# A change to a kernel

A Trainium2 kernel in Tile for eight cores. Each change is traced through the code before it is run; then its result is given, and at the end why.

## The inputs

From the reference program:

~~~python
D_MODEL = 1024
BATCH = 1
SEQ = 1024
DEPTH = 1
CHUNK = 64
N_MIXERS = 2
D_FF = 2816
N_Q_HEADS = 16
N_KV_HEADS = 4
HEAD_DIM = 64
GQA_GROUP = N_Q_HEADS // N_KV_HEADS
Q_DIM = N_Q_HEADS * HEAD_DIM
KV_DIM = N_KV_HEADS * HEAD_DIM
QKV_DIM = Q_DIM + 2 * KV_DIM
WINDOW = 128
WINDOW_CHUNKS = WINDOW // CHUNK
N_PREV_CHUNKS = WINDOW_CHUNKS - 1
KEY_SPAN = WINDOW_CHUNKS * CHUNK
EXPAND = 2
D_INNER = EXPAND * D_MODEL
SSM_HEAD_DIM = 64
SSM_HEADS = D_INNER // SSM_HEAD_DIM
SSM_GROUPS = 8
HEADS_PER_GROUP = SSM_HEADS // SSM_GROUPS
D_STATE = 128
CONV_WIDTH = 4
CONV_DIM = D_INNER + 2 * SSM_GROUPS * D_STATE
IN_PROJ_DIM = D_INNER + CONV_DIM + SSM_HEADS
DT_MIN = 0.001
DT_MAX = 0.1
NORM_EPS = 1e-6
kernel_name = "hybrid_swa_sink_mamba2_macaron"
~~~

The reference program's inputs, by name, type and shape, before any split over the cores:

~~~text
x: bfloat16 [1, 1024, 1024]
ffn1_norm: bfloat16 [1, 1024]
ffn1_w_gate: bfloat16 [1, 1024, 2816]
ffn1_w_up: bfloat16 [1, 1024, 2816]
ffn1_w_down: bfloat16 [1, 2816, 1024]
mix_norm: bfloat16 [1, 1024]
ffn2_norm: bfloat16 [1, 1024]
ffn2_w_gate: bfloat16 [1, 1024, 2816]
ffn2_w_up: bfloat16 [1, 1024, 2816]
ffn2_w_down: bfloat16 [1, 2816, 1024]
attn_w_qkv: bfloat16 [1, 1024, 1536]
attn_b_qkv: bfloat16 [1, 1536]
attn_sinks: bfloat16 [1, 16]
attn_w_o: bfloat16 [1, 1024, 1024]
attn_b_o: bfloat16 [1, 1024]
ssm_w_in: bfloat16 [0, 1024, 6176]
ssm_conv_w: bfloat16 [0, 4, 4096]
ssm_conv_b: bfloat16 [0, 4096]
ssm_dt_bias: bfloat16 [0, 32]
ssm_a_log: bfloat16 [0, 32]
ssm_d: bfloat16 [0, 32]
ssm_norm: bfloat16 [0, 2048]
ssm_w_out: bfloat16 [0, 2048, 1024]
final_norm: bfloat16 [1024]
~~~

## The kernel

This version passes the check below.

~~~python
import numpy as np
import concourse.bass as bass
from concourse import mybir
from concourse.libnrt import (
    PhysicalAddress,
    get_dma_mask_from_physical,
    logical_to_physical_core_id,
)
F32 = mybir.dt.float32
F16 = mybir.dt.float16
BF16 = mybir.dt.bfloat16
ALU = mybir.AluOpType
ACTF = mybir.ActivationFunctionType
AX = mybir.AxisListType
POOL = mybir.EngineType.Pool
ORDERED = {POOL, mybir.EngineType.SP, mybir.EngineType.PE, mybir.EngineType.DVE, mybir.EngineType.Activation}
P = 128
D = 1024
KT = 8
FS = 1408
CH = [256, 384, 384, 384]
CH0 = [0, 256, 640, 1024]
ASCALE = 1.0 / 16.0
def input_shard_spec():
    return {
        "ffn1_w_gate": (None, None, "hbm"),
        "ffn1_w_up": (None, None, "hbm"),
        "ffn1_w_down": (None, "hbm", None),
        "ffn2_w_gate": (None, None, "hbm"),
        "ffn2_w_up": (None, None, "hbm"),
        "ffn2_w_down": (None, "hbm", None),
        "attn_w_o": (None, "hbm", None),
        "attn_sinks": (None, "hbm"),
    }
def kernel(tc, ins, outs):
    nc = tc.nc
    out = outs[0]
    first_np = np.ones((8, P, 3), np.float32)
    first_np[:, :, 1] = 0.0
    first_np[0:2, :, 0] = 0.0
    first_np[0:2, :, 1] = 1.0
    first_np[0:2, 0:64, 2] = 0.5
    first_dram = nc.inline_tensor(first_np, name="first_chunk")
    ident_dram = nc.inline_tensor(np.eye(P, dtype=np.float16), name="ident16")
    from contextlib import ExitStack
    with ExitStack() as es:
        cst = es.enter_context(tc.sbuf_pool(name="cst", bufs=1))
        wp = es.enter_context(tc.sbuf_pool(name="wp", bufs=1))
        ap = es.enter_context(tc.sbuf_pool(name="ap", bufs=1))
        sp = es.enter_context(tc.sbuf_pool(name="sp", bufs=2))
        sgp = es.enter_context(tc.sbuf_pool(name="sgp", bufs=4))
        acc = es.enter_context(tc.psum_pool(name="acc", bufs=6))
        yps = es.enter_context(tc.psum_pool(name="yps", bufs=1))
        es.enter_context(tc.manual_schedule(engines=ORDERED))
        ident = cst.tile([P, P], F16, name="ident")
        rows1 = cst.tile([8, P], BF16, name="rows1")
        stream = []
        def after(d, other, reason):
            tc.add_manual_dep(
                d.ins, other.ins.name, mybir.DependencyInfo(mybir.DependencyClass.Sync, mybir.DependencyReason.DATA), reason=reason
            )
        def wload(dst, src, depth=3, gate=None):
            d = nc.sync.dma_start(out=dst, in_=src)
            if len(stream) >= depth:
                after(d, stream[-depth], "short weight queue")
            if gate is not None:
                after(d, gate, "the exchange goes first")
            stream.append(d)
        pids = [nc.scalar.partition_id()]
        x_sb = [ap.tile([P, D], BF16, name=f"x{b}") for b in range(2)]
        def load_x(b, sl):
            q, pid = (nc.scalar, nc.sync)[b], pids[b]
            q.dma_start(out=x_sb[b][:, sl], in_=ins["x"][0][bass.ds((pid // 2) * P + b * 512, P), sl])
        H = [slice(0, 512), slice(512, 1024)]
        for sl in H:
            load_x(0, sl)
        nc.scalar.preload_act_table(ACTF.Exp)
        def load_gu(n, c, depth=3):
            wg = wp.tile([P, KT, CH[c]], BF16, name=f"wg_{n}_{c}", tag=f"wg{c}")
            wu = wp.tile([P, KT, CH[c]], BF16, name=f"wu_{n}_{c}", tag=f"wu{c}")
            ks = 4 if c == 0 else 2
            for k in range(0, KT, ks):
                for t, s in ((wg, "gate"), (wu, "up")):
                    src = ins[f"ffn{n}_w_{s}"][0].rearrange("(k p) f -> p k f", p=P)
                    wload(t[:, k : k + ks, :], src[:, k : k + ks, CH0[c] : CH0[c] + CH[c]], depth)
                    if n == 1 and c == 0 and k == 0 and s == "gate":
                        nc.sync.dma_start(out=ident[:], in_=ident_dram[:])
                        nc.sync.dma_start(out=rows1[:], in_=ins["ffn1_norm"][0].rearrange("(k p) -> k p", p=P))
                        pids.append(nc.sync.partition_id())
                if n == 1 and c == 0 and k == 0:
                    load_x(1, slice(0, 1024))
            return wg, wu
        def load_wd(n, depth=3):
            tiles = [wp.tile([P, 2 if f < 10 else 1, D], BF16, name=f"wd_{n}_{f}", tag=f"wd{f}") for f in range(0, 11, 2)]
            src = ins[f"ffn{n}_w_down"][0].rearrange("(k p) d -> p k d", p=P)
            for sl in H:
                for i, t in enumerate(tiles):
                    wload(t[:, :, sl], src[:, 2 * i : min(2 * i + 2, 11), sl], depth)
            return [tiles[f // 2][:, f % 2, :] for f in range(11)]
        gu1 = [load_gu(1, c, 5) for c in range(4)]
        wd1 = load_wd(1, 5)
        hb_s = pids[1] % 2
        wqkv = ins["attn_w_qkv"][0].rearrange("(k p) f -> p k f", p=P)
        wk = wp.tile([P, KT, P], BF16, name="wk")
        wv = wp.tile([P, KT, P], BF16, name="wv")
        wq = wp.tile([P, KT, 512], BF16, name="wq")
        wo = wp.tile([P, 4, D], BF16, name="wo")
        boB = cst.tile([P, D], BF16, name="boB")
        fnB = cst.tile([P, D], BF16, name="fnB")
        for k in (0, 4):
            wload(wv[:, k : k + 4, :], wqkv[:, k : k + 4, bass.ds(hb_s * 128 + 1280, 128)])
        def load_attn(gate):
            for k in (0, 4):
                wload(wk[:, k : k + 4, :], wqkv[:, k : k + 4, bass.ds(hb_s * 128 + 1024, 128)], gate=None if k else gate)
            for k in range(0, 8, 2):
                wload(wq[:, k : k + 2, :], wqkv[:, k : k + 2, bass.ds(hb_s * 512, 512)])
            wload(boB[:], ins["attn_b_o"][:, :].to_broadcast([P, D]))
            wosrc = ins["attn_w_o"][0].rearrange("(k p) d -> p k d", p=P)
            for k in range(4):
                wload(wo[:, k, :], wosrc[:, k, :])
        def load_ffn2():
            gu = [load_gu(2, c) for c in range(4)]
            wd = load_wd(2)
            wload(fnB[:], ins["final_norm"][None, :].to_broadcast([P, D]))
            return gu, wd
        warm_w = cst.tile([P, 512], BF16, name="warm_w")
        nc.vector.memset(warm_w[:], 0.0)
        def keep_warm(n):
            wps = acc.tile([P, 512], F32, name="wps", tag="acc")
            for i in range(n):
                nc.tensor.matmul(wps[:], warm_w[:, 0:P], warm_w[:], start=True, stop=True)
        keep_warm(5)
        ident_b = cst.tile([P, P], BF16, name="ident_b")
        nc.vector.tensor_copy(ident_b[:], ident[:])
        mhalf = cst.tile([P, 1], F32, name="mhalf")
        nc.vector.memset(mhalf[:], -0.5)
        cols = cst.tile([P, 32], F32, name="cols")
        cols1 = cst.tile([P, 8], F32, name="cols1")
        cols_ps = acc.tile([P, 32], BF16, name="cols_ps", tag="acc")
        nc.tensor.transpose(cols_ps[:, 0:8], rows1[:], ident_b[0:8, 0:8])
        nc.vector.tensor_copy(cols1[:], cols_ps[:, 0:8])
        keep_warm(8)
        rows = cst.tile([32, P], BF16, name="rows")
        bvB = cst.tile([P, P], BF16, name="bvB")
        sinkB = cst.tile([P, 8], BF16, name="sinkB")
        first = cst.tile([P, 3], F32, name="first")
        k_own = cst.tile([P, 2, 64], F16, name="k_own")
        nsink = cst.tile([P, 8], F32, name="nsink")
        sinkf = cst.tile([P, 8], F32, name="sinkf")
        def load_consts():
            pid_g = nc.gpsimd.partition_id()
            hb_g = pid_g % 2
            bq = ins["attn_b_qkv"]
            nc.gpsimd.memset(rows[:], 0.0)
            nc.gpsimd.dma_start(out=rows[8:16, :], in_=ins["mix_norm"][0].rearrange("(k p) -> k p", p=P))
            nc.gpsimd.dma_start(out=rows[16:24, :], in_=ins["ffn2_norm"][0].rearrange("(k p) -> k p", p=P))
            nc.gpsimd.dma_start(out=rows[0:4, :], in_=bq[0][bass.ds(hb_g * 512, 512)].rearrange("(k p) -> k p", p=P))
            nc.gpsimd.dma_start(out=rows[4:5, :], in_=bq[:, bass.ds(hb_g * 128 + 1024, 128)])
            nc.gpsimd.dma_start(out=bvB[:], in_=bq[:, bass.ds(hb_g * 128 + 1280, 128)].to_broadcast([P, P]))
            nc.gpsimd.dma_start(out=sinkB[:], in_=ins["attn_sinks"][:, :].to_broadcast([P, 8]))
            nc.gpsimd.dma_start(out=first[:], in_=first_dram[bass.ds(pid_g, 1), :, :].rearrange("o p c -> (o p) c"))
        def prep_consts():
            cps = acc.tile([P, 32], BF16, name="cps", tag="acc")
            nc.tensor.transpose(cps[:, 0:24], rows[0:24, :], ident_b[0:24, 0:24])
            nc.vector.tensor_copy(cols[:, 0:24], cps[:, 0:24])
            nc.vector.tensor_scalar(nsink[:], sinkB[:], -1.0, None, op0=ALU.mult)
            nc.vector.tensor_copy(sinkf[:], sinkB[:])
        def sumsq(x_t, halves=((0, 512), (512, 512))):
            ss = sp.tile([P, 2], F32, name="ss", tag="ss")
            for i, (a, n) in enumerate(halves):
                junk = sp.tile([P, n], F16, name="junk", tag="junk")
                nc.scalar.activation(junk[:], x_t[:, a : a + n], ACTF.Square, scale=1.0 / 32.0, accum_out=ss[:, i : i + 1])
            return ss
        def rstd_of(ss, n, before_last=None):
            r = sp.tile([P, 1], F32, name="rstd", tag="rstd")
            nc.gpsimd.tensor_scalar(ss[:, 0:1], ss[:, 0:1], 1e-6, None, op0=ALU.add)
            for i in range(1, n):
                if i == n - 1 and before_last is not None:
                    before_last()
                nc.gpsimd.tensor_tensor(ss[:, 0:1], ss[:, 0:1], ss[:, i : i + 1], op=ALU.add)
            nc.gpsimd.tensor_tensor(r[:], ss[:, 0:1], mhalf[:], op=ALU.pow)
            return r
        KORD = [5, 0, 1, 6, 2, 3, 4, 7]
        def normalize(x_t, r):
            hn = sp.tile([P, D], F16, name="hn", tag="hn")
            nc.vector.tensor_scalar(hn[:, 0:640], x_t[:, 0:640], r[:], None, op0=ALU.mult)
            nc.scalar.activation(hn[:, 640:1024], x_t[:, 640:1024], ACTF.Copy, scale=r[:])
            return hn
        def to_T(hn, wc, widx, dst):
            for a, n in ((0, 2), (2, 3), (5, 3)):
                tp = acc.tile([P, n, P], F16, name="tp", tag="acc")
                for k in range(n):
                    nc.tensor.transpose(tp[:, k, :], hn[:, (a + k) * P : (a + k + 1) * P], ident[:])
                if a < 5:
                    nc.vector.tensor_tensor(
                        dst[:, a : a + n, :], tp[:], wc[:, widx + a : widx + a + n].unsqueeze(2).to_broadcast([P, n, P]), op=ALU.mult
                    )
                else:
                    for k in range(n):
                        nc.scalar.activation(dst[:, a + k, :], tp[:, k, :], ACTF.Copy, scale=wc[:, widx + a + k : widx + a + k + 1])
        CI = [(c, fi) for c in range(4) for fi in range(CH[c] // P)]
        def gate_up_mm(wgu, f, hT):
            c, fi = CI[f]
            gu = acc.tile([P, 2, P], F32, name="gu", tag="acc")
            for j, w in enumerate(wgu[c]):
                for k in KORD:
                    nc.tensor.matmul(gu[:, j, :], w[:, k, fi * P : (fi + 1) * P], hT[:, k, :], start=(k == KORD[0]), stop=(k == KORD[-1]))
            return gu
        def gate_up_act(gu, f, act):
            th = sgp.tile([P, P], F32, name="th", tag="th")
            nc.scalar.activation(th[:], gu[:, 0, :], ACTF.Tanh, scale=0.5)
            vv = sgp.tile([P, P], F32, name="vv", tag="vv")
            nc.vector.scalar_tensor_tensor(vv[:], th[:], 1.0, gu[:, 0, :], op0=ALU.add, op1=ALU.mult)
            nc.vector.scalar_tensor_tensor(act[:, f, :], gu[:, 1, :], 0.5 * ASCALE, vv[:], op0=ALU.mult, op1=ALU.mult)
        def gate_up(wgu, f, hT, act):
            gate_up_act(gate_up_mm(wgu, f, hT), f, act)
        def new_y(own_banks=True):
            if own_banks:
                return [yps.tile([P, 512], F32, name="y0", tag="y0"), yps.tile([P, 384], F32, name="y1", tag="y1"), None]
            return [None, None, None]
        def y_tile(y, i):
            if y[i] is None:
                y[i] = acc.tile([P, PIECES[i].stop - PIECES[i].start], F32, name=f"y{i}", tag="acc")
            return y[i]
        PIECES = [slice(0, 512), slice(512, 896), slice(896, 1024)]
        def down(y, i, act, wd, fs=range(11)):
            y_tile(y, i)
            for f in fs:
                nc.tensor.matmul(y[i][:], act[:, f, :], wd[f][:, PIECES[i]], start=(f == 0), stop=(f == 10))
        class Exchange:
            def __init__(self, key, y, base, mul):
                self.key, self.y, self.base, self.mul = key, y, base, mul
                self.ys = sp.tile([P, D], F16, name="ys", tag="ys")
                self.xr = sp.tile([P, D], F32, name="xr", tag="xr")
                self.xn = ap.tile([P, D], F32, name="xn%d%d" % key, tag="x%d%d" % (key[0] % 2, key[1]))
                self.ss = sp.tile([P, 3], F32, name="ss", tag="ss")
            def evict(self, i, eng):
                sl = PIECES[i]
                if eng is nc.scalar:
                    return nc.scalar.activation(self.ys[:, sl], self.y[i][:], ACTF.Copy, scale=self.mul)
                return nc.vector.tensor_scalar(self.ys[:, sl], self.y[i][:], self.mul, None, op0=ALU.mult)
            def send(self):
                dst = yrecv[self.key]
                for arm in arms():
                    pa = phys(arm, (arm.logical % 8) ^ 1)
                    for i, sl in enumerate(PIECES):
                        cc.remote_dma(
                            dst[:, sl],
                            self.ys[:, sl],
                            remote_sem=sem_y[self.key][i],
                            pid=pa.pnc,
                            routing_id=pa.rid,
                            dma_engine_mask=mask_of(arm, pa),
                        )
            def base_add(self, i):
                sl = PIECES[i]
                nc.vector.scalar_tensor_tensor(self.xr[:, sl], self.y[i][:], self.mul, self.base[:, sl], op0=ALU.mult, op1=ALU.add)
            def base_add_pool(self, i):
                sl = PIECES[i]
                nc.gpsimd.tensor_tensor(self.xr[:, sl], self.ys[:, sl], self.base[:, sl], op=ALU.add)
            def merge(self, i):
                sl = PIECES[i]
                dst = yrecv[self.key]
                cc.wait_inc(sem_y[self.key][i], 16, acquire=[dst[:, sl]])
                nc.vector.tensor_tensor(self.xn[:, sl], dst[:, sl], self.xr[:, sl], op=ALU.add)
            def square(self, i):
                sl = PIECES[i]
                junk = sp.tile([P, 512], F16, name="junk", tag="junk")
                nc.scalar.activation(
                    junk[:, 0 : sl.stop - sl.start], self.xn[:, sl], ACTF.Square, scale=1.0 / 32.0, accum_out=self.ss[:, i : i + 1]
                )
            def first(self):
                self.evict(0, nc.scalar)
                self.base_add(0)
            def second(self, merge0=True):
                last = self.evict(1, nc.scalar)
                if merge0:
                    self.merge(0)
                self.base_add(1)
                return last
            def third(self):
                self.evict(2, nc.scalar)
                self.send()
                self.base_add(2)
            def rest(self, merge0=False):
                if merge0:
                    self.merge(0)
                self.square(0)
                for i in (1, 2):
                    self.merge(i)
                    self.square(i)
            def rstd(self, before_last=None):
                return rstd_of(self.ss, 3, before_last)
        MF = 0.5 / ASCALE
        hT1 = [ap.tile([P, KT, P], F16, name=f"hT1_{b}") for b in range(2)]
        act1 = [ap.tile([P, 11, P], F16, name=f"act1_{b}", tag=f"act{b}") for b in range(2)]
        r0 = rstd_of(sumsq(x_sb[0]), 2)
        hn0 = normalize(x_sb[0], r0)
        to_T(hn0, cols1, 0, hT1[0])
        r1 = rstd_of(sumsq(x_sb[1]), 2)
        gate_up(gu1, 0, hT1[0], act1[0])
        hn1 = normalize(x_sb[1], r1)
        gate_up(gu1, 1, hT1[0], act1[0])
        to_T(hn1, cols1, 0, hT1[1])
        load_consts()
        yrecv = {(s, b): ap.tile([P, D], F16, name=f"yr_{s}_{b}") for s in (1, 2, 3) for b in range(2)}
        hx_recv = [ap.tile([P, 2, P], F16, name=f"hx_recv{b}") for b in range(2)]
        hx_send = [ap.tile([P, 2, P], F16, name=f"hx_send{b}") for b in range(2)]
        gath = [ap.tile([P, 3, D], (BF16, F16)[b], name=f"gath{b}") for b in range(2)]
        gath_r = ap.tile([P, 3], F32, name="gath_r")
        for b in range(2):
            nc.gpsimd.memset(hx_send[b][0:64, 1, :], 0.0)
            nc.gpsimd.memset(gath[b][:], 0.0)
        nc.gpsimd.memset(gath_r[:], 0.0)
        cc = es.enter_context(
            tc.collective(
                replica_groups=[list(range(8))],
                shared_outs=[t[:] for t in yrecv.values()] + [h[:] for h in hx_recv] + [g[:] for g in gath] + [gath_r[:]],
                sems=24,
            )
        )
        sem_y = {k: cc.sems[3 * i : 3 * i + 3] for i, k in enumerate(yrecv)}
        sem_h = cc.sems[18:20]
        sem_g = [[cc.sems[20]] * 3, cc.sems[21:24]]
        def phys(arm, r):
            base = arm.logical - arm.logical % 8
            return PhysicalAddress.from_phys(logical_to_physical_core_id(base + r, arm.node_id_4, trn_type="TRN2"))
        def mask_of(arm, pa):
            return get_dma_mask_from_physical(arm.pa.phys, pa.phys)
        def mask8(arm, pa):
            m = mask_of(arm, pa)
            return sum(1 << i for i in [i for i in range(16) if m >> i & 1][:8])
        def arms():
            return tc.SwitchCoreId([POOL], n=512)
        def halo_send(b):
            for arm in arms():
                rk = arm.logical % 8
                pa = phys(arm, (rk + 2) % 8)
                m = mask8(arm, pa)
                if rk < 6:
                    cc.remote_dma(hx_recv[b][:], hx_send[b][:], remote_sem=sem_h[b], pid=pa.pnc, routing_id=pa.rid, dma_engine_mask=m)
                elif b == 0:
                    for o in range(2):
                        cc.remote_dma(hx_recv[o][:], hx_send[0][:], remote_sem=sem_h[o], pid=pa.pnc, routing_id=pa.rid, dma_engine_mask=m)
        qT = [ap.tile([P, 4, P], F16, name=f"qT{b}") for b in range(2)]
        kT = [ap.tile([P, 2, 192], F16, name=f"kT{b}") for b in range(2)]
        vP = [[ap.tile([P, P], F16, name=f"vP{b}{i}") for i in range(2)] for b in range(2)]
        hT2 = [ap.tile([P, KT, P], F16, name=f"hT2_{b}") for b in range(2)]
        def kv(b):
            h = hT2[b]
            kp = acc.tile([P, P], F32, name="kp", tag="acc")
            vp = acc.tile([P, P], F32, name="vp", tag="acc")
            for k in KORD:
                nc.tensor.matmul(kp[:], wk[:, k, :], h[:, k, :], start=(k == KORD[0]), stop=(k == KORD[-1]))
            for k in KORD:
                nc.tensor.matmul(vp[:], h[:, k, :], wv[:, k, :], start=(k == KORD[0]), stop=(k == KORD[-1]))
            lo, hi = slice(0, 64), slice(64, 128)
            nc.scalar.activation(kT[b][lo, 0, 64:192], kp[lo, :], ACTF.Identity, bias=cols[lo, 4:5])
            nc.scalar.activation(kT[b][hi, 1, 64:192], kp[hi, :], ACTF.Identity, bias=cols[hi, 4:5])
            nc.vector.tensor_copy(kT[b][hi, 0, 64:192], kT[b][lo, 0, 64:192])
            nc.vector.tensor_copy(kT[b][lo, 1, 64:192], kT[b][hi, 1, 64:192])
            nc.vector.tensor_copy(hx_send[b][:, 0, :].rearrange("p (v t) -> p v t", v=2), kT[b][:, :, 128:192])
            nc.vector.tensor_tensor(hx_send[b][64:128, 1, :], vp[64:128, :], bvB[64:128, :], op=ALU.add)
            halo_send(b)
            return vp
        def v_pairs(b, vp):
            if b == 0:
                nc.vector.tensor_scalar(k_own[:], kT[b][:, :, 64:128], first[:, 1:2], None, op0=ALU.mult)
            nc.vector.tensor_tensor(vP[b][1][:], vp[:], bvB[:], op=ALU.add)
            nc.vector.tensor_tensor(vP[b][0][64:128, :], vp[0:64, :], bvB[0:64, :], op=ALU.add)
        def q_proj(b, split=True, before_last=None):
            h = hT2[b]
            for jp in range(2):
                qp = acc.tile([P, 2, P], F32, name="qp", tag="acc")
                for j in range(2):
                    if jp + j == 2 and before_last is not None:
                        before_last()
                    for k in KORD:
                        nc.tensor.matmul(
                            qp[:, j, :], wq[:, k, (2 * jp + j) * P : (2 * jp + j + 1) * P], h[:, k, :], start=(k == KORD[0]), stop=(k == KORD[-1])
                        )
                for j in (2 * jp, 2 * jp + 1):
                    if jp == 0 or not split:
                        nc.scalar.activation(qT[b][:, j, :], qp[:, j - 2 * jp, :], ACTF.Identity, bias=cols[:, j : j + 1])
                    else:
                        nc.vector.tensor_scalar(qT[b][:, j, :], qp[:, j - 2, :], cols[:, j : j + 1], None, op0=ALU.add)
        def halo_in(b):
            cc.wait_inc(sem_h[b], 8, acquire=[hx_recv[b][:]])
            hk = hx_recv[b][:, 0, :].rearrange("p (v t) -> p v t", v=2)
            if b == 0:
                nc.vector.scalar_tensor_tensor(kT[b][:, :, 0:64], hk, first[:, 0:1], k_own[:], op0=ALU.mult, op1=ALU.add)
                nc.vector.tensor_scalar(vP[b][0][0:64, :], hx_recv[b][64:128, 1, :], first[64:128, 0:1], None, op0=ALU.mult)
            else:
                nc.vector.tensor_copy(kT[b][:, :, 0:64], hk)
                nc.vector.tensor_copy(vP[b][0][0:64, :], hx_recv[b][64:128, 1, :])
        def scores(b, e):
            sc = acc.tile([P, 4, P], F32, name=f"sc{e}", tag="acc")
            rs = slice(e * 64, e * 64 + 64)
            for i in (1, 0):
                for jj in range(4):
                    nc.tensor.matmul(
                        sc[i * 64 : i * 64 + 64, jj, :],
                        qT[b][rs, jj, i * 64 : i * 64 + 64],
                        kT[b][rs, jj // 2, i * 64 : i * 64 + P],
                        start=True,
                        stop=True,
                    )
            return sc
        def softmax_tiles():
            pr = sp.tile([P, 2, 4, P], F16, name="pr", tag="pr")
            return [pr] + [sp.tile([P, 2, 4], F32, name=n, tag=n) for n in ("mx", "nm", "sm", "st", "ri")]
        def row_max(sc, sfx, e):
            pr, mx, nm, sm, st, ri = sfx
            sk = [t[:].rearrange("p (j e) -> p e j", e=2) for t in (nsink, sinkf)]
            nc.vector.tensor_reduce(mx[:, e, :], sc[:], axis=AX.X, op=ALU.max)
            nc.vector.scalar_tensor_tensor(nm[:, e], mx[:, e], -0.125, sk[0][:, e], op0=ALU.mult, op1=ALU.min)
            nc.vector.tensor_tensor(st[:, e], nm[:, e], sk[1][:, e], op=ALU.add)
        def exps(sc, sfx, e, jjs=range(4)):
            pr, mx, nm, sm, st, ri = sfx
            for jj in jjs:
                nc.scalar.activation(
                    pr[:, e, jj, :], sc[:, jj, :], ACTF.Exp, bias=nm[:, e, jj : jj + 1], scale=0.125, accum_out=sm[:, e, jj : jj + 1]
                )
            if jjs[-1] == 3:
                nc.scalar.activation(st[:, e], st[:, e], ACTF.Exp)
        def softmax_scale(sfx, e, b):
            pr, mx, nm, sm, st, ri = sfx
            if b == 0:
                nc.vector.scalar_tensor_tensor(ri[:, e], sm[:, e], first[:, 2:3], st[:, e], op0=ALU.mult, op1=ALU.add)
            else:
                nc.vector.tensor_tensor(ri[:, e], sm[:, e], st[:, e], op=ALU.add)
            nc.vector.reciprocal(ri[:, e], ri[:, e])
            for jj in range(4):
                nc.vector.tensor_scalar(pr[:, e, jj, :], pr[:, e, jj, :], ri[:, e, jj : jj + 1], None, op0=ALU.mult)
        def p_transpose(pr, pt, e):
            pt_ps = acc.tile([P, 4, P], F16, name="pt_ps", tag="acc")
            for jj in range(4):
                nc.tensor.transpose(pt_ps[:, jj, :], pr[:, e, jj, :], ident[:])
            nc.scalar.activation(pt[:, e], pt_ps[:], ACTF.Copy)
        def pv(b, pt):
            oT = sp.tile([P, 4, P], F16, name="oT", tag="oT")
            for jp in range(2):
                op = acc.tile([P, 2, P], F32, name="op", tag="acc")
                for e in range(2):
                    for j in range(2):
                        for i in range(2):
                            nc.tensor.matmul(
                                op[e * 64 : e * 64 + 64, j, i * 64 : i * 64 + 64],
                                vP[b][i][:, jp * 64 : jp * 64 + 64],
                                pt[:, e, 2 * jp + j, i * 64 : i * 64 + 64],
                                start=True,
                                stop=True,
                            )
                if jp == b:
                    nc.scalar.activation(oT[:, 2 * jp : 2 * jp + 2], op[:], ACTF.Copy)
                else:
                    nc.vector.tensor_copy(oT[:, 2 * jp : 2 * jp + 2], op[:])
            return oT
        def w_o(y, i, oT):
            y_tile(y, i)
            for j in range(4):
                nc.tensor.matmul(y[i][:], oT[:, j, :], wo[:, j, PIECES[i]], start=(j == 0), stop=(j == 3))
        def add_bo(x):
            nc.gpsimd.tensor_tensor(x[:], x[:], boB[:], op=ALU.add)
        out_v = out[0].rearrange("(b g p) d -> b p g d", b=2, p=P)
        def final0(ex):
            xf = sp.tile([P, D], F32, name="xf", tag="xr")
            fo = ap.tile([P, D], BF16, name="fo0")
            for sl in PIECES:
                nc.vector.tensor_tensor(xf[:, sl], ex.xn[:, sl], fnB[:, sl], op=ALU.mult)
            r = ex.rstd()
            nc.vector.tensor_scalar(fo[:, 0:640], xf[:, 0:640], r[:], None, op0=ALU.mult)
            nc.scalar.activation(fo[:, 640:1024], xf[:, 640:1024], ACTF.Copy, scale=r[:])
            for arm in arms():
                rk = arm.logical % 8
                pa = phys(arm, 0)
                sl = H[rk % 2]
                if rk // 2 > 0:
                    cc.remote_dma(
                        gath[0][:, rk // 2 - 1, sl],
                        fo[:, sl],
                        remote_sem=sem_g[0][0],
                        pid=pa.pnc,
                        routing_id=pa.rid,
                        dma_engine_mask=mask8(arm, pa),
                    )
                if rk == 0:
                    cc.wait_inc(sem_g[0][0], 48, acquire=[gath[0][:]])
            nc.sync.dma_start(out=out_v[0][:, 0, :], in_=fo[:])
            nc.sync.dma_start(out=out_v[0][:, 1:4, :], in_=gath[0][:])
        def final1(ex):
            xf = sp.tile([P, D], F16, name="xf1", tag="ys")
            fo = ap.tile([P, 4, D], BF16, name="fo1")
            for sl in PIECES:
                nc.vector.tensor_tensor(xf[:, sl], ex.xn[:, sl], fnB[:, sl], op=ALU.mult)
            def to_rank0(arm, dst, src):
                pa = phys(arm, 0)
                cc.remote_dma(
                    dst,
                    src,
                    remote_sem=sem_g[1][arm.logical % 8 // 2 - 1],
                    pid=pa.pnc,
                    routing_id=pa.rid,
                    dma_engine_mask=mask8(arm, pa),
                )
            def send_rows():
                for arm in arms():
                    g = arm.logical % 8 // 2
                    if g > 0:
                        for sl in PIECES[1:] if arm.logical % 2 else PIECES[:1]:
                            to_rank0(arm, gath[1][:, g - 1, sl], xf[:, sl])
            r = ex.rstd(send_rows)
            for arm in arms():
                g = arm.logical % 8 // 2
                if g > 0 and arm.logical % 2 == 0:
                    to_rank0(arm, gath_r[:, g - 1 : g], r[:])
                if arm.logical % 8 == 0:
                    for i in range(3):
                        cc.wait_inc(sem_g[1][i], 32, acquire=[gath[1][:, i, :], gath_r[:, i : i + 1]])
            nc.vector.tensor_scalar(fo[:, 0, 0:640], xf[:, 0:640], r[:], None, op0=ALU.mult)
            nc.scalar.activation(fo[:, 0, 640:1024], xf[:, 640:1024], ACTF.Copy, scale=r[:])
            nc.sync.dma_start(out=out_v[1][:, 0, :], in_=fo[:, 0, :])
            for g in range(1, 4):
                nc.vector.tensor_scalar(fo[:, g, 0:800], gath[1][:, g - 1, 0:800], gath_r[:, g - 1 : g], None, op0=ALU.mult)
                nc.scalar.activation(fo[:, g, 800:1024], gath[1][:, g - 1, 800:1024], ACTF.Copy, scale=gath_r[:, g - 1 : g])
                nc.sync.dma_start(out=out_v[1][:, g, :], in_=fo[:, g, :])
        def g1(b, *fs):
            for f in fs:
                gate_up(gu1, f, hT1[b], act1[b])
        g1(1, 0, 1)
        g1(0, 2, 3, 4)
        g1(1, 2)
        g1(0, 5, 6, 7)
        prep_consts()
        g1(0, 8, 9, 10)
        y = new_y()
        ex = Exchange((1, 0), y, x_sb[0], MF)
        down(y, 0, act1[0], wd1)
        ex.first()
        down(y, 1, act1[0], wd1)
        last = ex.second()
        down(y, 2, act1[0], wd1)
        ex.third()
        load_attn(last)
        gu2, wd2 = load_ffn2()
        ex.rest()
        r = ex.rstd()
        g1(1, 3)
        hn = normalize(ex.xn, r)
        late = [gate_up_mm(gu1, f, hT1[1]) for f in (4, 5, 6)]
        to_T(hn, cols, 8, hT2[0])
        gate_up_act(late[0], 4, act1[1])
        x1 = [ex.xn, None]
        vp = kv(0)
        add_bo(x1[0])
        gate_up_act(late[1], 5, act1[1])
        v_pairs(0, vp)
        q_proj(0)
        gate_up_act(late[2], 6, act1[1])
        sfx = softmax_tiles()
        gu = gate_up_mm(gu1, 7, hT1[1])
        y = new_y()
        ex11 = Exchange((1, 1), y, x_sb[1], MF)
        down(y, 0, act1[1], wd1, range(0, 2))
        halo_in(0)
        sc0 = scores(0, 0)
        row_max(sc0, sfx, 0)
        sc1 = scores(0, 1)
        row_max(sc1, sfx, 1)
        gate_up_act(gu, 7, act1[1])
        exps(sc0, sfx, 0)
        gu = gate_up_mm(gu1, 8, hT1[1])
        softmax_scale(sfx, 0, 0)
        gate_up_act(gu, 8, act1[1])
        exps(sc1, sfx, 1)
        late = [gate_up_mm(gu1, f, hT1[1]) for f in (9, 10)]
        softmax_scale(sfx, 1, 0)
        down(y, 0, act1[1], wd1, range(2, 6))
        pt = sp.tile([P, 2, 4, P], F16, name="pt", tag="pt")
        p_transpose(sfx[0], pt, 0)
        p_transpose(sfx[0], pt, 1)
        down(y, 0, act1[1], wd1, range(6, 8))
        oT = pv(0, pt)
        gate_up_act(late[0], 9, act1[1])
        gate_up_act(late[1], 10, act1[1])
        down(y, 0, act1[1], wd1, range(8, 9))
        y2 = new_y(False)
        ex20 = Exchange((2, 0), y2, x1[0], 1.0)
        w_o(y2, 0, oT)
        ex20.evict(0, nc.scalar)
        ex20.base_add(0)
        w_o(y2, 1, oT)
        ex20.evict(1, nc.scalar)
        w_o(y2, 2, oT)
        ex20.evict(2, nc.scalar)
        ex20.send()
        ex20.base_add(1)
        ex20.base_add(2)
        down(y, 0, act1[1], wd1, range(9, 11))
        ex11.evict(0, nc.scalar)
        down(y, 1, act1[1], wd1)
        for i in range(3):
            ex20.merge(i)
            ex20.square(i)
        r = ex20.rstd()
        ex11.base_add(0)
        ex11.evict(1, nc.scalar)
        hn = normalize(ex20.xn, r)
        ex11.base_add_pool(1)
        keep_warm(5)
        hT3 = [ap.tile([P, KT, P], F16, name=f"hT3_{b}", tag=f"hT2_{b}") for b in range(2)]
        act2 = [ap.tile([P, 11, P], F16, name=f"act2_{b}", tag=f"act{b}") for b in range(2)]
        to_T(hn, cols, 16, hT3[0])
        down(y, 2, act1[1], wd1)
        ex11.evict(2, nc.scalar)
        ex11.send()
        ex11.merge(0)
        ex11.square(0)
        ex11.base_add(2)
        ex11.merge(1)
        ex11.square(1)
        def g2(b, *fs):
            for f in fs:
                gate_up(gu2, f, hT3[b], act2[b])
        late = [gate_up_mm(gu2, 0, hT3[0])]
        ex11.merge(2)
        ex11.square(2)
        gate_up_act(late[0], 0, act2[0])
        r = ex11.rstd()
        g2(0, 1)
        hn = normalize(ex11.xn, r)
        x1[1] = ex11.xn
        late = [gate_up_mm(gu2, f, hT3[0]) for f in (2, 3)]
        to_T(hn, cols, 8, hT2[1])
        gate_up_act(late[0], 2, act2[0])
        gate_up_act(late[1], 3, act2[0])
        gu = gate_up_mm(gu2, 4, hT3[0])
        vp = kv(1)
        gate_up_act(gu, 4, act2[0])
        add_bo(x1[1])
        v_pairs(1, vp)
        q_proj(1)
        late = [gate_up_mm(gu2, f, hT3[0]) for f in (5, 6)]
        gate_up_act(late[0], 5, act2[0])
        halo_in(1)
        sfx = softmax_tiles()
        sc0 = scores(1, 0)
        row_max(sc0, sfx, 0)
        sc1 = scores(1, 1)
        row_max(sc1, sfx, 1)
        gate_up_act(late[1], 6, act2[0])
        exps(sc0, sfx, 0)
        gu = gate_up_mm(gu2, 7, hT3[0])
        softmax_scale(sfx, 0, 1)
        gate_up_act(gu, 7, act2[0])
        exps(sc1, sfx, 1)
        late = [gate_up_mm(gu2, f, hT3[0]) for f in (8, 9)]
        softmax_scale(sfx, 1, 1)
        pt = sp.tile([P, 2, 4, P], F16, name="pt", tag="pt")
        p_transpose(sfx[0], pt, 0)
        y = new_y()
        ex30 = Exchange((3, 0), y, ex20.xn, MF)
        y2 = new_y(False)
        ex21 = Exchange((2, 1), y2, x1[1], 1.0)
        down(y, 0, act2[0], wd2, range(0, 3))
        p_transpose(sfx[0], pt, 1)
        gate_up_act(late[0], 8, act2[0])
        gu = gate_up_mm(gu2, 10, hT3[0])
        oT = pv(1, pt)
        gate_up_act(late[1], 9, act2[0])
        gate_up_act(gu, 10, act2[0])
        down(y, 0, act2[0], wd2, range(3, 5))
        w_o(y2, 0, oT)
        ex21.evict(0, nc.scalar)
        ex21.base_add(0)
        w_o(y2, 1, oT)
        ex21.evict(1, nc.scalar)
        w_o(y2, 2, oT)
        ex21.evict(2, nc.scalar)
        ex21.send()
        ex21.base_add(1)
        ex21.base_add(2)
        down(y, 0, act2[0], wd2, range(5, 11))
        for i in range(3):
            ex21.merge(i)
            ex21.square(i)
        r = ex21.rstd()
        ex30.evict(0, nc.scalar)
        hn = normalize(ex21.xn, r)
        ex30.base_add(0)
        down(y, 1, act2[0], wd2)
        keep_warm(1)
        to_T(hn, cols, 16, hT3[1])
        ex30.second()
        down(y, 2, act2[0], wd2)
        ex30.third()
        g2(1, 0, 1)
        ex30.rest()
        g2(1, 2, 3)
        final0(ex30)
        g2(1, 4, 5, 6, 7, 8, 9, 10)
        y = new_y()
        ex31 = Exchange((3, 1), y, ex21.xn, MF)
        down(y, 0, act2[1], wd2)
        ex31.first()
        down(y, 1, act2[1], wd2)
        ex31.second()
        down(y, 2, act2[1], wd2)
        ex31.third()
        ex31.rest()
        final1(ex31)
~~~

## The check

Each version is built for the chip and then run in the instruction-level simulator with its race detector on. The run must end, and the outputs must be finite and agree with the reference within bounds. A version can fail by a data race, a semaphore race, a deadlock, NaN or inf, wrong values, a read of memory that it has not written, or a refusal by the build. The simulator fills memory that was never written with NaN and refuses most reads of bytes that still belong to an earlier tile. Tile gives a tile its slot at its first write; tiles of one tag take their slots in the order in which the code first writes them, while other ready work may be reordered; a deadlock over slots is found when the kernel is built. The race detector takes semaphore waits and drains, with what follows from them, as order. Queue order serves between TensorE's matmuls and transposes, except in the row-tile case below; on another engine it does not order a compute instruction's write after an earlier compute instruction's read, whatever the distance. It also counts as data races, when nothing orders them, two engines on one PSUM bank and 32-partition quadrant, reads included; two matmuls from different row tiles of one tiling mode into one bank and quadrant; and two Pool instructions in which different Q7 cores both read or both write the same 16 partitions, the cores being counted from each operand's start partition. A wait on an engine's compute instruction covers its earlier compute instructions. Most reads of SBUF or PSUM bytes last written under another tensor's name are refused, padding included.

## Change 1, to the kernel above

~~~diff
--- before.py
+++ after.py
@@ -115,9 +115,10 @@
             for k in range(0, 8, 2):
                 wload(wq[:, k : k + 2, :], wqkv[:, k : k + 2, bass.ds(hb_s * 512, 512)])
             wload(boB[:], ins["attn_b_o"][:, :].to_broadcast([P, D]))
+        def load_wo(gate):
             wosrc = ins["attn_w_o"][0].rearrange("(k p) d -> p k d", p=P)
             for k in range(4):
-                wload(wo[:, k, :], wosrc[:, k, :])
+                wload(wo[:, k, :], wosrc[:, k, :], gate=None if k else gate)
         def load_ffn2():
             gu = [load_gu(2, c) for c in range(4)]
             wd = load_wd(2)
@@ -145,8 +146,8 @@
         sinkB = cst.tile([P, 8], BF16, name="sinkB")
         first = cst.tile([P, 3], F32, name="first")
         k_own = cst.tile([P, 2, 64], F16, name="k_own")
-        nsink = cst.tile([P, 8], F32, name="nsink")
-        sinkf = cst.tile([P, 8], F32, name="sinkf")
+        nsink = cst.tile([P, 2, 2, 2], F32, name="nsink")
+        sinkf = cst.tile([P, 2, 2, 2], F32, name="sinkf")
         def load_consts():
             pid_g = nc.gpsimd.partition_id()
             hb_g = pid_g % 2
@@ -163,8 +164,10 @@
             cps = acc.tile([P, 32], BF16, name="cps", tag="acc")
             nc.tensor.transpose(cps[:, 0:24], rows[0:24, :], ident_b[0:24, 0:24])
             nc.vector.tensor_copy(cols[:, 0:24], cps[:, 0:24])
-            nc.vector.tensor_scalar(nsink[:], sinkB[:], -1.0, None, op0=ALU.mult)
-            nc.vector.tensor_copy(sinkf[:], sinkB[:])
+            for h in range(2):
+                src = sinkB[:, 4 * h : 4 * h + 4].rearrange("p (j e) -> p e j", e=2)
+                nc.vector.tensor_scalar(nsink[:, h], src, -1.0, None, op0=ALU.mult)
+                nc.vector.tensor_copy(sinkf[:, h], src)
         def sumsq(x_t, halves=((0, 512), (512, 512))):
             ss = sp.tile([P, 2], F32, name="ss", tag="ss")
             for i, (a, n) in enumerate(halves):
@@ -360,9 +363,9 @@
             nc.vector.tensor_copy(kT[b][hi, 0, 64:192], kT[b][lo, 0, 64:192])
             nc.vector.tensor_copy(kT[b][lo, 1, 64:192], kT[b][hi, 1, 64:192])
             nc.vector.tensor_copy(hx_send[b][:, 0, :].rearrange("p (v t) -> p v t", v=2), kT[b][:, :, 128:192])
-            nc.vector.tensor_tensor(hx_send[b][64:128, 1, :], vp[64:128, :], bvB[64:128, :], op=ALU.add)
+            last = nc.vector.tensor_tensor(hx_send[b][64:128, 1, :], vp[64:128, :], bvB[64:128, :], op=ALU.add)
             halo_send(b)
-            return vp
+            return vp, last
         def v_pairs(b, vp):
             if b == 0:
                 nc.vector.tensor_scalar(k_own[:], kT[b][:, :, 64:128], first[:, 1:2], None, op0=ALU.mult)
@@ -393,72 +396,73 @@
             else:
                 nc.vector.tensor_copy(kT[b][:, :, 0:64], hk)
                 nc.vector.tensor_copy(vP[b][0][0:64, :], hx_recv[b][64:128, 1, :])
-        def scores(b, e):
-            sc = acc.tile([P, 4, P], F32, name=f"sc{e}", tag="acc")
-            rs = slice(e * 64, e * 64 + 64)
+        def scores(b, h):
+            sc = acc.tile([P, 4, P], F32, name=f"sc{h}", tag="acc")
             for i in (1, 0):
-                for jj in range(4):
-                    nc.tensor.matmul(
-                        sc[i * 64 : i * 64 + 64, jj, :],
-                        qT[b][rs, jj, i * 64 : i * 64 + 64],
-                        kT[b][rs, jj // 2, i * 64 : i * 64 + P],
-                        start=True,
-                        stop=True,
-                    )
+                for e in range(2):
+                    rs = slice(e * 64, e * 64 + 64)
+                    for j in range(2):
+                        nc.tensor.matmul(
+                            sc[i * 64 : i * 64 + 64, 2 * e + j, :],
+                            qT[b][rs, 2 * h + j, i * 64 : i * 64 + 64],
+                            kT[b][rs, h, i * 64 : i * 64 + P],
+                            start=True,
+                            stop=True,
+                        )
             return sc
         def softmax_tiles():
             pr = sp.tile([P, 2, 4, P], F16, name="pr", tag="pr")
             return [pr] + [sp.tile([P, 2, 4], F32, name=n, tag=n) for n in ("mx", "nm", "sm", "st", "ri")]
-        def row_max(sc, sfx, e):
+        def row_max(sc, sfx, h):
             pr, mx, nm, sm, st, ri = sfx
-            sk = [t[:].rearrange("p (j e) -> p e j", e=2) for t in (nsink, sinkf)]
-            nc.vector.tensor_reduce(mx[:, e, :], sc[:], axis=AX.X, op=ALU.max)
-            nc.vector.scalar_tensor_tensor(nm[:, e], mx[:, e], -0.125, sk[0][:, e], op0=ALU.mult, op1=ALU.min)
-            nc.vector.tensor_tensor(st[:, e], nm[:, e], sk[1][:, e], op=ALU.add)
-        def exps(sc, sfx, e, jjs=range(4)):
+            sk = [t[:, h].rearrange("p e j -> p (e j)") for t in (nsink, sinkf)]
+            nc.vector.tensor_reduce(mx[:, h, :], sc[:], axis=AX.X, op=ALU.max)
+            nc.vector.scalar_tensor_tensor(nm[:, h], mx[:, h], -0.125, sk[0], op0=ALU.mult, op1=ALU.min)
+            nc.vector.tensor_tensor(st[:, h], nm[:, h], sk[1], op=ALU.add)
+        def exps(sc, sfx, h, ns=range(4)):
             pr, mx, nm, sm, st, ri = sfx
-            for jj in jjs:
+            for n in ns:
                 nc.scalar.activation(
-                    pr[:, e, jj, :], sc[:, jj, :], ACTF.Exp, bias=nm[:, e, jj : jj + 1], scale=0.125, accum_out=sm[:, e, jj : jj + 1]
+                    pr[:, h, n, :], sc[:, n, :], ACTF.Exp, bias=nm[:, h, n : n + 1], scale=0.125, accum_out=sm[:, h, n : n + 1]
                 )
-            if jjs[-1] == 3:
-                nc.scalar.activation(st[:, e], st[:, e], ACTF.Exp)
-        def softmax_scale(sfx, e, b):
+                if n == 0:
+                    nc.scalar.activation(st[:, h], st[:, h], ACTF.Exp)
+        def softmax_scale(sfx, h, b):
             pr, mx, nm, sm, st, ri = sfx
-            if b == 0:
-                nc.vector.scalar_tensor_tensor(ri[:, e], sm[:, e], first[:, 2:3], st[:, e], op0=ALU.mult, op1=ALU.add)
-            else:
-                nc.vector.tensor_tensor(ri[:, e], sm[:, e], st[:, e], op=ALU.add)
-            nc.vector.reciprocal(ri[:, e], ri[:, e])
-            for jj in range(4):
-                nc.vector.tensor_scalar(pr[:, e, jj, :], pr[:, e, jj, :], ri[:, e, jj : jj + 1], None, op0=ALU.mult)
-        def p_transpose(pr, pt, e):
-            pt_ps = acc.tile([P, 4, P], F16, name="pt_ps", tag="acc")
-            for jj in range(4):
-                nc.tensor.transpose(pt_ps[:, jj, :], pr[:, e, jj, :], ident[:])
-            nc.scalar.activation(pt[:, e], pt_ps[:], ACTF.Copy)
-        def pv(b, pt):
-            oT = sp.tile([P, 4, P], F16, name="oT", tag="oT")
-            for jp in range(2):
-                op = acc.tile([P, 2, P], F32, name="op", tag="acc")
-                for e in range(2):
-                    for j in range(2):
-                        for i in range(2):
-                            nc.tensor.matmul(
-                                op[e * 64 : e * 64 + 64, j, i * 64 : i * 64 + 64],
-                                vP[b][i][:, jp * 64 : jp * 64 + 64],
-                                pt[:, e, 2 * jp + j, i * 64 : i * 64 + 64],
-                                start=True,
-                                stop=True,
-                            )
-                if jp == b:
-                    nc.scalar.activation(oT[:, 2 * jp : 2 * jp + 2], op[:], ACTF.Copy)
+            for lo in (0, 2):
+                t = slice(lo, lo + 2)
+                if b == 0:
+                    nc.vector.scalar_tensor_tensor(ri[:, h, t], sm[:, h, t], first[:, 2:3], st[:, h, t], op0=ALU.mult, op1=ALU.add)
                 else:
-                    nc.vector.tensor_copy(oT[:, 2 * jp : 2 * jp + 2], op[:])
-            return oT
-        def w_o(y, i, oT):
+                    nc.vector.tensor_tensor(ri[:, h, t], sm[:, h, t], st[:, h, t], op=ALU.add)
+                nc.vector.reciprocal(ri[:, h, t], ri[:, h, t])
+                for n in (lo, lo + 1):
+                    nc.vector.tensor_scalar(pr[:, h, n, :], pr[:, h, n, :], ri[:, h, n : n + 1], None, op0=ALU.mult)
+        def p_transpose(pr, pt, h):
+            for lo, n in ((0, 4),) if h == 0 else ((0, 2), (2, 2)):
+                pt_ps = acc.tile([P, n, P], F16, name="pt_ps", tag="acc")
+                for k in range(n):
+                    nc.tensor.transpose(pt_ps[:, k, :], pr[:, h, lo + k, :], ident[:])
+                if lo == 0:
+                    nc.scalar.activation(pt[:, h, lo : lo + n], pt_ps[:], ACTF.Copy)
+                else:
+                    nc.vector.tensor_copy(pt[:, h, lo : lo + n], pt_ps[:])
+        def pv(b, pt, h, oT):
+            op = acc.tile([P, 2, P], F32, name="op", tag="acc")
+            for e in range(2):
+                for j in range(2):
+                    for i in range(2):
+                        nc.tensor.matmul(
+                            op[e * 64 : e * 64 + 64, j, i * 64 : i * 64 + 64],
+                            vP[b][i][:, h * 64 : h * 64 + 64],
+                            pt[:, h, 2 * e + j, i * 64 : i * 64 + 64],
+                            start=True,
+                            stop=True,
+                        )
+            nc.scalar.activation(oT[:, 2 * h : 2 * h + 2], op[:], ACTF.Copy)
+        def w_o(y, i, oT, h):
             y_tile(y, i)
-            for j in range(4):
+            for j in (2 * h, 2 * h + 1):
                 nc.tensor.matmul(y[i][:], oT[:, j, :], wo[:, j, PIECES[i]], start=(j == 0), stop=(j == 3))
         def add_bo(x):
             nc.gpsimd.tensor_tensor(x[:], x[:], boB[:], op=ALU.add)
@@ -542,7 +546,6 @@
         down(y, 2, act1[0], wd1)
         ex.third()
         load_attn(last)
-        gu2, wd2 = load_ffn2()
         ex.rest()
         r = ex.rstd()
         g1(1, 3)
@@ -551,7 +554,9 @@
         to_T(hn, cols, 8, hT2[0])
         gate_up_act(late[0], 4, act1[1])
         x1 = [ex.xn, None]
-        vp = kv(0)
+        vp, last = kv(0)
+        load_wo(last)
+        gu2, wd2 = load_ffn2()
         add_bo(x1[0])
         gate_up_act(late[1], 5, act1[1])
         v_pairs(0, vp)
@@ -575,28 +580,32 @@
         exps(sc1, sfx, 1)
         late = [gate_up_mm(gu1, f, hT1[1]) for f in (9, 10)]
         softmax_scale(sfx, 1, 0)
-        down(y, 0, act1[1], wd1, range(2, 6))
         pt = sp.tile([P, 2, 4, P], F16, name="pt", tag="pt")
+        oT = sp.tile([P, 4, P], F16, name="oT", tag="oT")
         p_transpose(sfx[0], pt, 0)
+        down(y, 0, act1[1], wd1, range(2, 4))
+        pv(0, pt, 0, oT)
+        down(y, 0, act1[1], wd1, range(4, 5))
         p_transpose(sfx[0], pt, 1)
-        down(y, 0, act1[1], wd1, range(6, 8))
-        oT = pv(0, pt)
         gate_up_act(late[0], 9, act1[1])
-        gate_up_act(late[1], 10, act1[1])
-        down(y, 0, act1[1], wd1, range(8, 9))
         y2 = new_y(False)
         ex20 = Exchange((2, 0), y2, x1[0], 1.0)
-        w_o(y2, 0, oT)
+        for i in range(3):
+            w_o(y2, i, oT, 0)
+        pv(0, pt, 1, oT)
+        gate_up_act(late[1], 10, act1[1])
+        down(y, 0, act1[1], wd1, range(5, 6))
+        w_o(y2, 0, oT, 1)
         ex20.evict(0, nc.scalar)
+        w_o(y2, 1, oT, 1)
+        ex20.evict(1, nc.vector)
         ex20.base_add(0)
-        w_o(y2, 1, oT)
-        ex20.evict(1, nc.scalar)
-        w_o(y2, 2, oT)
+        w_o(y2, 2, oT, 1)
         ex20.evict(2, nc.scalar)
         ex20.send()
         ex20.base_add(1)
         ex20.base_add(2)
-        down(y, 0, act1[1], wd1, range(9, 11))
+        down(y, 0, act1[1], wd1, range(6, 11))
         ex11.evict(0, nc.scalar)
         down(y, 1, act1[1], wd1)
         for i in range(3):
@@ -635,7 +644,7 @@
         gate_up_act(late[0], 2, act2[0])
         gate_up_act(late[1], 3, act2[0])
         gu = gate_up_mm(gu2, 4, hT3[0])
-        vp = kv(1)
+        vp, _ = kv(1)
         gate_up_act(gu, 4, act2[0])
         add_bo(x1[1])
         v_pairs(1, vp)
@@ -657,30 +666,33 @@
         late = [gate_up_mm(gu2, f, hT3[0]) for f in (8, 9)]
         softmax_scale(sfx, 1, 1)
         pt = sp.tile([P, 2, 4, P], F16, name="pt", tag="pt")
+        oT = sp.tile([P, 4, P], F16, name="oT", tag="oT")
         p_transpose(sfx[0], pt, 0)
+        gate_up_act(late[0], 8, act2[0])
+        gu = gate_up_mm(gu2, 10, hT3[0])
+        pv(1, pt, 0, oT)
         y = new_y()
         ex30 = Exchange((3, 0), y, ex20.xn, MF)
         y2 = new_y(False)
         ex21 = Exchange((2, 1), y2, x1[1], 1.0)
-        down(y, 0, act2[0], wd2, range(0, 3))
         p_transpose(sfx[0], pt, 1)
-        gate_up_act(late[0], 8, act2[0])
-        gu = gate_up_mm(gu2, 10, hT3[0])
-        oT = pv(1, pt)
         gate_up_act(late[1], 9, act2[0])
+        for i in range(3):
+            w_o(y2, i, oT, 0)
+        pv(1, pt, 1, oT)
         gate_up_act(gu, 10, act2[0])
-        down(y, 0, act2[0], wd2, range(3, 5))
-        w_o(y2, 0, oT)
+        down(y, 0, act2[0], wd2, range(0, 2))
+        w_o(y2, 0, oT, 1)
         ex21.evict(0, nc.scalar)
+        w_o(y2, 1, oT, 1)
+        ex21.evict(1, nc.vector)
         ex21.base_add(0)
-        w_o(y2, 1, oT)
-        ex21.evict(1, nc.scalar)
-        w_o(y2, 2, oT)
+        w_o(y2, 2, oT, 1)
         ex21.evict(2, nc.scalar)
         ex21.send()
         ex21.base_add(1)
         ex21.base_add(2)
-        down(y, 0, act2[0], wd2, range(5, 11))
+        down(y, 0, act2[0], wd2, range(2, 11))
         for i in range(3):
             ex21.merge(i)
             ex21.square(i)
~~~

### Trace

1. The hunks, in order.
 - `load_attn` loses the `wo` loads. A new `load_wo(gate)` issues them, its first DMA gated.
 - `nsink` and `sinkf` become [P,2,2,2]. `prep_consts` fills them per h from `sinkB`.
 - `kv` also returns its last VectorE instruction.
 - `scores(b, h)`: one `sc` tile (tag acc, one bank) now holds both e for one h.
 - `row_max`, `exps`, `softmax_scale`: indexed by h. The `st` Exp moves to after n == 0, and the scaling goes in two halves.
 - `p_transpose`: h = 1 uses two acc tiles, the second copied by VectorE.
 - `pv` and `w_o`: per h, with `oT` passed in.
 - Main body: `load_ffn2` comes after `kv(0)`; both attention blocks are reordered; evict 1 of ex20 and ex21 is on VectorE.

2. `load_wo`. The gate is the `tensor_tensor` that writes `hx_send[b][64:128, 1, :]`. Can the SP queue and VectorE wait on each other? That instruction needs `vp` (matmuls on `wv`, `hT2[0]`) and `bvB`. `wv` is issued early and `wk`/`wq` in `load_attn`, all ahead of `load_wo` on the SP queue; `bvB` comes by the Pool queue. Nothing it needs sits behind the gate. The first reader of `wo` is `w_o(y2, 0, oT, 0)`, later in the code. The ffn2 loads that follow reuse the wg, wu and wd tags, whose last readers are batch 1 of ffn1 on TensorE. Those readers need `wo` only from `w_o` on, and `wo` precedes the ffn2 loads on the queue. No cycle.

3. `nsink[:, h]` is [P,2,2], and `src` is `sinkB[:, 4h:4h+4]` viewed as (e, j) = column 4h + 2j + e. Before, for jj = 2h + j, the head was column 2jj + e = 4h + 2j + e. They are the same. `row_max` reads `t[:, h].rearrange("p e j -> p (e j)")`, four contiguous elements with n = 2e + j, matching the `sc` column 2e + j. The four writes (h = 0, 1) fill all 8 columns before use. The values agree.

4. `scores(b, h)`: the operand values. `qT[b][rs, 2h + j, ...]` and `kT[b][rs, h, ...]`; the old index was `jj // 2` = h. The result goes to column block 2e + j. Right numerically.

5. `scores(b, h)`: the array position of each matmul. Trip i = 1, h = 0:
 - e = 0, j = 0: contraction rows 0:64, output `sc[64:128, 0, :]`.
 - e = 0, j = 1: rows 0:64, output `sc[64:128, 1, :]`.
 - e = 1, j = 0: `rs = slice(64, 128)`, rows 64:128, output `sc[64:128, 2, :]`.
 - e = 1, j = 1: rows 64:128, output `sc[64:128, 3, :]`.
 `sc` is [P,4,128] F32 = 2048 bytes per partition, exactly one bank, so all four write one bank in quadrants 2 and 3. The TensorE page of the Trainium skill takes the row tile from the start partition of `lhsT`/`rhs` and the column tile from the output's start partition. So e = 0 is row tile 0 and e = 1 is row tile 64, both in the 64-by-64 mode (K = 64, M = 64).

6. Question: does anything order the e = 0 matmuls before the e = 1 matmuls? Both are on TensorE, and Tile gives such a pair queue order only; there is no semaphore between them. By the check's terms queue order serves between TensorE instructions except across row tiles. The PSUM page of the Trainium skill quotes that different row tiles cannot access one bank at the same time, that software must synchronise them, and that such writes into one bank and quadrant raise a collision. Disjoint columns (blocks 0,1 against 2,3) do not help, since the rule is by bank and quadrant. Between e = 0, j = 1 and e = 1, j = 0 the code has no instruction that waits. The second trip, i = 0, repeats it in quadrants 0 and 1: rows 0:64, then rows 64:128. The call with h = 1 and batch 1 do it again. Before the change, `rs` was fixed by the argument e for a whole `sc` tile, so each bank saw one row tile; `sc0` and `sc1` were separate banks.

7. Could the build fail before that, over acc slots (6)? Batch 0 in first-write order: sc0, sc1, gu8, late9, late10, pt_ps(0), op(0), pt_ps(1a), pt_ps(1b), y2_0, y2_1, y2_2, op(1).
 - At op(0): sc0 is released by `exps(sc0)`, already earlier on ScalarE.
 - pt_ps(1a) and (1b) take what sc1 and gu8 left; those readers are earlier too.
 - At y2_0..2: still held are late10 and, until their copies, the pt_ps and op tiles, whose copies precede in code. late9 is released by the act issued before `w_o`.
 - At op(1): late10, y2_0, y2_1, y2_2 and op(1) are 5 of 6.
 Slots come from a free pool, so late10's late release blocks nobody; a slot with an earlier release exists for each. Batch 1: gu10, y2_0..2 and op(1) likewise make 5, late8 and late9 being released before `w_o`. No deadlock follows from these counts.

8. `exps`: after n = 0, `st[:, h]` gets its Exp in place; it was written by `row_max` on VectorE and is read in `softmax_scale` afterwards, a tracked dependency. `sm` columns 0:4 are all written by the loop before `softmax_scale`. `softmax_scale` works on halves t = 0:2 and 2:4; columns 0..3 of `ri` are each written before use. Closed.

9. `p_transpose`, h = 1: tiles [P,2,P] F16, 256 unit-step elements per partition, each pair an aligned word. VectorE reads F16 from PSUM, which the PSUM page of the Trainium skill allows at element alignment, and writes `pt` in SBUF. `pt[:, 1, 0:2]` and `[2:4]` cover all four. Legal.

10. `pv`: K = 128 for every matmul, hence one row tile; outputs at partition 0 or 64. `oT[:, 2h:2h+2]` is written by ScalarE before `w_o` with that h. `w_o` starts at j = 0 in the h = 0 call and stops at j = 3 in the h = 1 call. Each y piece has its own bank, and the matmuls in between write other banks, so no `first_mm` clears its bits. `y2` pieces are evicted only after the h = 1 half. The downs cover 0:2, 2:4, 4:5, 5:6, 6:11 (batch 0) and 0:2, 2:11 (batch 1): all 11. f = 10 comes after `gate_up_act(late[1], 10, ...)`.

11. Weighing. Loads, sinks, softmax indices, slots and accumulation close. What stays open is step 6: in every `scores` call, two 64-row tiles write one PSUM bank and quadrant with only queue order between them. It occurs on every schedule, and the race detector should report it at the first `scores(0, 0)`. The forecast is a data race.

Verdict before the run: it fails with a data race (chance of passing: 4 in 100).

### Result

The version failed with a data race.

~~~text
concourse.bass_interp.WorkerRaceCondition: Worker process crashed during simulation: 1 (exit code 1), 2 (exit code 1), 3 (exit code 1), 4 (exit code 1), 5 (exit code 1), 6 (exit code 1), 7 (exit code 1), 8 (exit code 1)
Worker 1 raised bass_rust.PsumBankConflict: PSUM bank conflict (core 0): PE WRITE(sc0_3156) and the earlier PE WRITE(sc0_3156) both use PSUM bank 2, partitions 64-95, and nothing orders them: the earlier instruction is PE instruction #856 and engine PE is only synchronized with PE instructions through #784. PSUM collision: two Tensor Engine matmuls from different row tiles (stationary operands at SBUF partitions 0 and 64, tiling mode 64x64) write the same PSUM bank quadrant (partitions 64-127 and 64-127) without ordering. The PE array runs different row tiles of one tiling mode concurrently; o [cut]
Prior Instruction I-3158 :  PE Matmult out=[dt.float32@sc0_3156_set+32896:[[512, 64], [1, 128]]] in=[dt.float16@kT0_363_set+64:[[384, 64], [1, 128]], dt.float16@qT0_361_set+192:[[512, 64], [1, 64]]] start_tensor_calc=True stop_tensor_calc=True tile_size=(64, 64) tile_position=(0, 64) ldweights=False  layer=timed_kernel
Current Instruction I-3159 :  PE Matmult out=[dt.float32@sc0_3156_set+33024:[[512, 64], [1, 128]]] in=[dt.float16@kT0_363_set+24640:[[384, 64], [1, 128]], dt.float16@qT0_361_set+32832:[[512, 64], [1, 64]]] start_tensor_calc=True stop_tensor_calc=True tile_size=(64, 64) tile_position=(64, 64) ldweights=False  layer=timed_kernel
Prior Instruction Traceback:
File "kernel.py", line 571, in kernel
sc0 = scores(0, 0)
File "kernel.py", line 405, in scores
nc.tensor.matmul(
~~~

## Trying a fix

Steps 5 and 6 found this: in scores(0, 0), I-3158 is e = 0, j = 1 (stationary partition 0) and I-3159 is e = 1, j = 0 (partition 64), both into sc0_3156, bank 2. Each e needs its own bank; head pairs can stay grouped by h.

~~~diff
--- before.py
+++ after.py
@@ -398,5 +398,5 @@
                 nc.vector.tensor_copy(vP[b][0][0:64, :], hx_recv[b][64:128, 1, :])
         def scores(b, h):
-            sc = acc.tile([P, 4, P], F32, name=f"sc{h}", tag="acc")
+            sc = [acc.tile([P, 2, P], F32, name=f"sc{h}{e}", tag="acc") for e in range(2)]
             for i in (1, 0):
                 for e in range(2):
@@ -404,5 +404,5 @@
                     for j in range(2):
                         nc.tensor.matmul(
-                            sc[i * 64 : i * 64 + 64, 2 * e + j, :],
+                            sc[e][i * 64 : i * 64 + 64, j, :],
                             qT[b][rs, 2 * h + j, i * 64 : i * 64 + 64],
                             kT[b][rs, h, i * 64 : i * 64 + P],
@@ -417,5 +417,6 @@
             pr, mx, nm, sm, st, ri = sfx
             sk = [t[:, h].rearrange("p e j -> p (e j)") for t in (nsink, sinkf)]
-            nc.vector.tensor_reduce(mx[:, h, :], sc[:], axis=AX.X, op=ALU.max)
+            for e in range(2):
+                nc.vector.tensor_reduce(mx[:, h, 2 * e : 2 * e + 2], sc[e][:], axis=AX.X, op=ALU.max)
             nc.vector.scalar_tensor_tensor(nm[:, h], mx[:, h], -0.125, sk[0], op0=ALU.mult, op1=ALU.min)
             nc.vector.tensor_tensor(st[:, h], nm[:, h], sk[1], op=ALU.add)
@@ -424,5 +425,5 @@
             for n in ns:
                 nc.scalar.activation(
-                    pr[:, h, n, :], sc[:, n, :], ACTF.Exp, bias=nm[:, h, n : n + 1], scale=0.125, accum_out=sm[:, h, n : n + 1]
+                    pr[:, h, n, :], sc[n // 2][:, n % 2, :], ACTF.Exp, bias=nm[:, h, n : n + 1], scale=0.125, accum_out=sm[:, h, n : n + 1]
                 )
                 if n == 0:
~~~

Each score bank now receives one row tile, and the reductions and exponentials keep the order 2e + j. The new risk is acc slots: four score tiles plus gu7 or gu8 make five of six in batch 0, and likewise gu6 or gu7 in batch 1; all other readers stand earlier in the code. Later phases of the change have not yet run in the simulator, so a hidden second fault remains possible, though steps 7 to 10 held. Chance of passing: 86 in 100.

The patched version passed the check.

The run confirms that the score groups now build, end and give right values on all cores, though not on a chip. The patch cures the fault: each of the two values of `e` has its own bank, with no added wait. Grouping by `h` stays. The price is four score banks per attention block instead of two, and two `tensor_reduce` calls per `row_max` instead of one. `pv` has K = 128 and needs no mending.

## Why change 1 failed

The deciding rule is stated by the check and by the Trainium skill's PSUM page: different row tiles of one tiling mode must not write one bank and quadrant unordered. The original `scores(b, e)` fixed `rs` for a whole tile, so each bank saw one row tile.

A chip would be harmed too: the same page measures such writes as error 1004 at 4 or more fp32 columns per matmul, and each matmul here writes 128.

The trace in hindsight. Steps 5 and 6 decided it and hold. The result shows that the build ends, so step 7's doubt about slots is settled for the failing version; its free-pool remark rests on Tile's allocator, not on printed kernel lines. The simulation stopped in `scores(0, 0)`, so for that version the softmax, `pv` and `w_o` steps were not run. The patched version keeps them, adapts the `sc` indices in `row_max` and `exps`, and passed, so no second fault was hidden. With it, the acc count that step 7 made for the failing version also had to be made again for four score tiles, and the build accepted it.

To carry over. When matmuls with K below 128 are regrouped, list for each PSUM bank and quadrant the start partitions of the operands that feed it. Two different row tiles of one tiling mode there need separate PSUM tiles, or a wait or an explicit drain between them, even when their columns are disjoint.
